# A change to a kernel

A Trainium2 kernel in raw Bass. Each change is traced through the code before it is run; then its result is given, and at the end why.

## The inputs

From the reference program:

~~~python
D_MODEL = 1024
BATCH = 1
SEQ = 1024
DEPTH = 1
CHUNK = 64
QBLOCK = 128
EPS = 1e-6
GLA_HEADS = 4
GLA_DK = 64
GLA_DV = 128
GLA_GATE_RANK = 16
GLA_GATE_NORMALIZER = 16.0
GLA_LOG_GATE_MIN = -1.0
MLA_HEADS = 8
MLA_Q_RANK = 256
MLA_KV_RANK = 128
MLA_NOPE = 64
MLA_ROPE = 32
MLA_V = 64
ROPE_BASE = 10000.0
GLA_QK_W = GLA_HEADS * GLA_DK
GLA_V_W = GLA_HEADS * GLA_DV
D_PROJ = 2 * GLA_QK_W + 2 * GLA_V_W + GLA_GATE_RANK + MLA_Q_RANK + MLA_KV_RANK + MLA_ROPE
D_MIX = GLA_V_W + MLA_HEADS * MLA_V
D_FF = 4 * D_MODEL
kernel_name = 'hymba_gla_mla_sqrelu_chunk_causal'
_drawn_inputs = setup_inputs
def setup_inputs(seed: int = 0) -> dict:
    key = jax.random.key(seed)
    ks = jax.random.split(key, 20)
    f32 = jnp.float32
    def w(k, shape, fan_in):
        return jax.random.normal(k, shape, f32) * fan_in ** -0.5
    def gain(k, shape):
        return 1.0 + 0.05 * jax.random.normal(k, shape, f32)
    x = jax.random.normal(ks[0], (BATCH, SEQ, D_MODEL), f32)
    offset = jax.random.randint(ks[1], (BATCH, 1), 0, 64, dtype=jnp.int32) * CHUNK
    positions = (offset + jnp.arange(SEQ, dtype=jnp.int32)[None, :]).astype(jnp.int32)
    return {
        'x': x,
        'positions': positions,
        'attn_norm': gain(ks[2], (DEPTH, D_MODEL)),
        'w_in': w(ks[3], (DEPTH, D_MODEL, D_PROJ), D_MODEL),
        'w_gate_up': w(ks[4], (DEPTH, GLA_GATE_RANK, GLA_QK_W), GLA_GATE_RANK),
        'b_gate': 0.1 * jax.random.normal(ks[5], (DEPTH, GLA_QK_W), f32),
        'gla_out_norm': gain(ks[6], (DEPTH, GLA_DV)),
        'q_a_norm': gain(ks[7], (DEPTH, MLA_Q_RANK)),
        'w_uq': w(ks[8], (DEPTH, MLA_Q_RANK, MLA_HEADS * (MLA_NOPE + MLA_ROPE)), MLA_Q_RANK),
        'kv_a_norm': gain(ks[9], (DEPTH, MLA_KV_RANK)),
        'w_ukv': w(ks[10], (DEPTH, MLA_KV_RANK, MLA_HEADS * (MLA_NOPE + MLA_V)), MLA_KV_RANK),
        'q_head_norm': gain(ks[11], (DEPTH, MLA_NOPE + MLA_ROPE)),
        'k_head_norm': gain(ks[12], (DEPTH, MLA_NOPE + MLA_ROPE)),
        'w_out': w(ks[13], (DEPTH, D_MIX, D_MODEL), D_MIX),
        'mlp_norm': gain(ks[14], (DEPTH, D_MODEL)),
        'w_up': w(ks[15], (DEPTH, D_MODEL, D_FF), D_MODEL),
        'w_down': w(ks[16], (DEPTH, D_FF, D_MODEL), D_FF),
    }
def setup_inputs(seed=0):
    import zlib
    import numpy as np
    out = dict(_drawn_inputs(seed))
    spreads = {}
    factors = {'b_gate': 15.71,
     'q_a_norm': 8.0,
     'kv_a_norm': 7.91,
     'q_head_norm': 8.0,
     'k_head_norm': 8.0,
     'w_gate_up': 7.217,
     'gla_out_norm': 8.0,
     'mlp_norm': 4.596}
    for name, (base, spread) in spreads.items():
        noise = np.random.default_rng([zlib.crc32(name.encode()), seed]).standard_normal(out[name].shape)
        drawn = base * np.exp(spread * noise) if base else spread * noise
        out[name] = jnp.asarray(drawn.astype(out[name].dtype))
    for name, factor in factors.items():
        out[name] = (out[name] * factor).astype(out[name].dtype)
    return out
~~~

## The kernel

This version passes the check below. Parts that the changes do not touch are left out, as marked.

~~~python
from contextlib import ExitStack
import concourse.bass as bass
from concourse import mybir
F32 = mybir.dt.float32
F32R = mybir.dt.float32r
I32 = mybir.dt.int32
ALU = mybir.AluOpType
ACT = mybir.ActivationFunctionType
AX = mybir.AxisListType
P = 128
T, D, FF = 1024, 1024, 4096
NB = T // P
KT = D // P
W = 512
# ... lines 15 to 17 left out
GH, GDK, GDV, GR = 4, 64, 128, 16
GT = GH * GDK // P
GATE_NORM, LOG_GATE_MIN = 16.0, -1.0
MH, QR, KVR, NOPE, ROPE, MV = 8, 256, 128, 64, 32, 64
DQK = NOPE + ROPE
# ... lines 23 to 40 left out
def layer(nc, x, positions, attn_norm, w_in, w_gate_up, b_gate, gla_out_norm, q_a_norm, w_uq,
# ... lines 42 to 49 left out
    with ctx:
        ctx.enter_context(nc.allow_non_contiguous_dma(reason="gains and positions of a few KB, laid by partition"))
        def sem(name):
            return ctx.enter_context(nc.semaphore(name))
        base = -(-nc.sbuf_base // 64) * 64
        KB = 1024
        def at(name, shape, offset, dt=F32):
            return nc.alloc_sbuf_tensor_at(name, shape, dt, offset=base + offset)
        A, B, X, E, RAW, GB, C = 0, 64 * KB, 128 * KB, 160 * KB, 192 * KB, 200 * KB, 204 * KB
        a_hi = at("a_hi", [P, KT, T], A, F32R)
        a_lo = at("a_lo", [P, KT, T], A + 32 * KB, F32R)
# ... lines 61 to 83 left out
        z_stage = at("z_stage", [P, 2, W], 170 * KB)
        zm = at("zm", [P, NB, ZM], 174 * KB)
        tanh_g = at("tanh_g", [P, W], 188 * KB)
        junk = at("junk", [P, QR], 190 * KB)
        gqk = at("gqk", [P, 2, DQK], GB)
        gn = at("gn", [P, GDV], GB + 768)
        wgate = at("wgate", [GR, GH * GDK], GB + 1280)
        zv = at("zv", [P, NB, W], B)
        zg = at("zg", [P, NB, W], 80 * KB)
        m_p = at("m_p", [P, 2, T], 96 * KB)
        m_v = at("m_v", [P, NB, MH * MV], 128 * KB)
        m_qT = at("m_qT", [DQK, 2, T], 144 * KB)
        m_kT = at("m_kT", [DQK, 2, T], 152 * KB)
        m_pT = at("m_pT", [P, 2, NB, P], 160 * KB)
        g_q, g_k, g_qs, g_ks, g_ke, g_qf = (at(f"g_{name}", [P, 2, GT, P], 168 * KB + 2 * KB * n)
                                            for n, name in enumerate(("q", "k", "qs", "ks", "ke", "qf")))
        sc = at("sc", [P, GH, P], 180 * KB)
# ... lines 101 to 106 stand in the diff
        xs = at("xs", [P, NB, D], X)
        act_hi = at("act_hi", [P, FT, T], E, F32R)
        act_lo = at("act_lo", [P, FT, T], E + 16 * KB, F32R)
        xn2 = at("xn2", [P, 2, D], E + 24 * KB)
        relu = at("relu", [P, 2, W], GB)
        q_d = nc.dram_tensor("q_heads", (MH, DQK, T), F32, kind="Internal").ap()
        k_d = nc.dram_tensor("k_heads", (MH, DQK, T), F32, kind="Internal").ap()
        v_d = nc.dram_tensor("v_heads", (NB, P, MH * MV), F32, kind="Internal").ap()
        z_d = nc.dram_tensor("z_gla", (2, NB, P, W), F32, kind="Internal").ap()
        place = [C]
        def small(name, shape, dt=F32):
            size = 4
            for n in shape[1:]:
                size *= n
            t = at(name, shape, place[0], dt)
            place[0] += -(-size // 32) * 32
            return t
        ident = small("ident", [P, P])
        causal = small("causal", [P, P], I32)
        cos = small("cos", [P, NB, HALF])
        sin = small("sin", [P, NB, HALF])
        pos = small("pos", [P, NB], I32)
        minus_half = small("minus_half", [P, 2 * MH])
        bg = small("bg", [P, GT])
        ga = small("ga", [P, 3])
        ssq = small("ssq", [P, 2, NB])
        rstd = small("rstd", [P, 2, NB])
        decay = small("decay", [P, GT, NB])
        g_ss = small("g_ss", [P, GH])
        g_rs = small("g_rs", [P, GH])
        c_ss = small("c_ss", [P, NB, 2])
        c_rs = small("c_rs", [P, NB, 2])
# ... lines 139 to 146 stand in the diff
            return ps[0:parts, n, :].rearrange("p (h c) -> p h c", c=P)
        x_in = [sem(f"x_in{b}") for b in range(NB)]
        raw_in = [sem(f"raw_in{s}") for s in range(RING)]
        gain_in, consts_in, phase_in, mla_w_in = sem("gain_in"), sem("consts_in"), sem("phase_in"), sem("mla_w_in")
        stored = sem("stored")
        ident_ready, pool_step, dve_step, act_step = sem("ident_ready"), sem("pool_step"), sem("dve_step"), sem("act_step")
        whi_done, wlo_done = sem("whi_done"), sem("wlo_done")
        ssq_ready, rstd_ready, xn_ready = sem("ssq_ready"), sem("rstd_ready"), sem("xn_ready")
        xT_ready, ahi_done, alo_done = sem("xT_ready"), sem("ahi_done"), sem("alo_done")
        z_ready, z_out = sem("z_ready"), sem("z_out")
        gqk_ready = sem("gqk_ready")
        rope_arg, rope_ready = sem("rope_arg"), sem("rope_ready")
        slice_free = sem("slice_free")
        qkT_ready, qkT_out, gateT_ready, gateT_out = sem("qkT_ready"), sem("qkT_out"), sem("gateT_ready"), sem("gateT_out")
        logit_ready, logit_out, softplus_ready = sem("logit_ready"), sem("logit_out"), sem("softplus_ready")
        from_mid, to_last, g_exp = sem("from_mid"), sem("to_last"), sem("g_exp")
        qs_ready, ke_ready, keT_ready, keT_out = sem("qs_ready"), sem("ke_ready"), sem("keT_ready"), sem("keT_out")
        tanh_ready, ones_ready = sem("tanh_ready"), sem("ones_ready")
        scT_ready, sc_ready, sc_zero, kv_ready, state_ready = sem("scT_ready"), sem("sc_ready"), sem("sc_zero"), sem("kv_ready"), sem("state_ready")
        o_ready, osq_ready, g_ss_ready, g_rs_ready, og_ready = sem("o_ready"), sem("osq_ready"), sem("g_ss_ready"), sem("g_rs_ready"), sem("og_ready")
        ogT_ready, g_mix_hi, g_mix_lo, cum_ready = sem("ogT_ready"), sem("g_mix_hi"), sem("g_mix_lo"), sem("cum_ready")
        qf_ready = sem("qf_ready")
        c_ss_ready, c_rs_ready, c_ready = sem("c_ss_ready"), sem("c_rs_ready"), sem("c_ready")
        cT_ready, cT_out, qkv_ready, qkv_out = sem("cT_ready"), sem("cT_out"), sem("qkv_ready"), sem("qkv_out")
        kpe_ready, sq_ready, h_ss_ready, h_rs_ready, qk_ready = sem("kpe_ready"), sem("sq_ready"), sem("h_ss_ready"), sem("h_rs_ready"), sem("qk_ready")
        headT_ready, qT_out, kT_out = sem("headT_ready"), sem("qT_out"), sem("kT_out")
        q_stored, k_stored, v_stored = sem("q_stored"), sem("k_stored"), sem("v_stored")
        z_stored = [sem(f"z_stored{n}") for n in range(2)]
# ... lines 175 to 182 stand in the diff
        block = ctx.enter_context(nc.Block())
        def raw_value(q, k):
# ... lines 185 to 200 stand in the diff
            def piece(q, k, src):
                if not (isinstance(q, int) and q == 0 and k < RING):
                    sp.wait_ge(wlo_done, KT * q + k - RING + 1)
                sp.dma_start(raw[:, k % RING, 0:src.shape[-1]], src).then_inc(raw_in[k % RING], 16)
            def in_piece(q, k):
                if q == 0:
                    piece(0, k, w_in_d[k, :, C_MLA:C_MLA + MLA_W])
                    sp.dma_start(raw[:, k % RING, MLA_W:ZM],
                                 w_in_d[k, :, C_GATE:C_GATE + GR]).then_inc(raw_in[k % RING], 16)
                else:
                    c = (C_V, C_G, C_QK)[q - 1]
# ... lines 212 to 233 stand in the diff
                        in_piece(q + 1, k)
                if q == 0:
                    sp.wait_ge(alo_done, 2 * NB)
                    sp.dma_start(m_uq[:, :, :], w_uq[0].rearrange("(k p) n -> p k n", p=P)).then_inc(mla_w_in, 16)
                    sp.dma_start(m_ukv[:, :], w_ukv[0]).then_inc(mla_w_in, 16)
# ... lines 239 to 242 left out
                        in_piece(q + 1, k)
                else:
# ... lines 245 to 263 stand in the diff
            sp.dma_start(zv[:, :, :], z_d[0].rearrange("b p n -> p b n")).then_inc(zv_in, 16)
            sp.dma_start(zg[:, :, :], z_d[1].rearrange("b p n -> p b n")).then_inc(zg_in, 16)
            for h in range(2, MH):
                head(h)
            sp.wait_ge(pv_done, len(STEPS))
            for b in range(NB):
                sp.dma_start(xs[:, b, :], x_d[b]).then_inc(x_in[b], 16)
# ... lines 271 to 282 left out
            for b in range(NB):
                sp.wait_ge(y_bank_free, 4 + 2 * NB * (FG - 1) + 2 * b + 2)
                sp.dma_start(out_d[b], xs[:, b, :]).then_inc(stored, 16)
            sp.wait_ge(stored, 16 * NB)
        @block.gpsimd
        def _(pool):
            steps = [0]
            def step(ins):
                steps[0] += 1
                ins.then_inc(pool_step, 1)
                pool.wait_ge(pool_step, steps[0])
            def rsqrt(dst, src, n, ready):
                step(pool.tensor_scalar(dst, src, 1.0 / n, EPS, ALU.mult, ALU.add))
                pool.tensor_tensor(dst, dst, minus_half[:, 0:dst.shape[-1]], ALU.pow).then_inc(ready, 1)
# ... lines 297 to 300 left out
            def low_part_at(half, count, k):
                pool.wait_ge(whi_done, count + k + 1)
                pool.tensor_tensor(w_lo[:, half, k, :], raw[:, k % RING, :],
                                   w_hi[:, half, k, :].bitcast(F32), ALU.subtract).then_inc(wlo_done, 1)
# ... lines 305 to 338 left out
            pool.dma_start(gqk[:, 0, :], q_head_norm[0].partition_broadcast(P)).then_inc(phase_in, 16)
            pool.dma_start(gqk[:, 1, :], k_head_norm[0].partition_broadcast(P)).then_inc(phase_in, 16)
            pool.dma_start(gn[:, :], gla_out_norm[0].partition_broadcast(P)).then_inc(phase_in, 16)
            pool.dma_start(wgate[:, :], w_gate_up[0]).then_inc(phase_in, 16)
# ... lines 343 to 353 stand in the diff
                    else:
                        pool.wait_ge(alo_done, 2 * NB)
# ... lines 356 to 362 stand in the diff
            for q in range(IN_GROUPS):
                for b in range(NB):
# ... lines 365 to 369 left out
            pool.wait_ge(kT_out, NB)
            pool.memset(sc[:, :, :], 0.0).then_inc(sc_zero, 1)
            pool.memset(state[:, :, :, :], 0.0).then_inc(sc_zero, 1)
            def decays(c):
                pool.wait_ge(qkT_out, c + 1)
                pool.wait_ge(g_exp, 4 * c + 3)
                pool.tensor_tensor(g_ke[:, c % 2, :, :], g_ke[:, c % 2, :, :], g_k[:, c % 2, :, :],
                                   ALU.mult).then_inc(ke_ready, 1)
                pool.wait_ge(g_exp, 4 * c + 4)
                pool.tensor_tensor(g_qf[:, c % 2, :, :], g_qf[:, c % 2, :, :], g_q[:, c % 2, :, :],
                                   ALU.mult).then_inc(qf_ready, 1)
# ... lines 381 to 384 left out
            for c in range(NB):
                if c >= 1:
                    out_rstd(c - 1)
# ... lines 388 to 393 stand in the diff
                    low_part(q, k)
            for k in range(KT):
# ... lines 396 to 401 left out
            with pool.Fori(1, FG) as g:
                for half in range(2):
                    for k in range(KT):
                        low_part_at(half, KT * (Q_UP + half) + 2 * KT * g, k)
        @block.scalar
        def _(act):
            steps = [0]
            def step(ins):
                steps[0] += 1
                ins.then_inc(act_step, 1)
                act.wait_ge(act_step, steps[0])
            def copy(dst, src, scale=1.0):
                return act.activation(dst, src, ACT.Copy, scale=scale)
            def in_high_part(q, k):
# ... lines 416 to 424 left out
                copy(wi_hi[:, n % SLICES, 0:width], raw[:, k % RING, 0:width]).then_inc(whi_done, 1)
            def high_part(q, k):
                act.wait_ge(raw_in[k % RING], raw_value(q, k))
                copy(w_hi[:, q % 2, k, :], raw[:, k % RING, :]).then_inc(whi_done, 1)
            def high_part_at(half, g, k):
                act.wait_ge(raw_in[k % RING], 16 * (2 * (Q_UP + half) + k // RING + 1) + 32 + 64 * g)
                copy(w_hi[:, half, k, :], raw[:, k % RING, :]).then_inc(whi_done, 1)
            def square_x(r, b):
                if NB * r + b:
                    act.wait_ge(ssq_ready, NB * r + b)
                act.activation(ps[:, 6:8, :].rearrange("p a n -> p (a n)"), (xs if r else x0)[:, b, :], ACT.Square,
                               accum_out=ssq[:, r, b:b + 1]).then_inc(ssq_ready, 1)
            def norm_hi(r, b):
                for j in range(2):
                    n = 2 * (NB * r + b) + j
                    act.wait_ge(xT_ready, n + 1)
                    copy(a_hi[:, 4 * j:4 * j + 4, b * P:(b + 1) * P], bank4(4 + j)).then_inc(ahi_done, 1)
# ... lines 442 to 446 left out
            def behind(s):
                if s == 1:
# ... lines 449 to 462 stand in the diff
                        if b or i:
# ... lines 464 to 470 stand in the diff
                        act.wait_ge(consts_in, 64)
                    act.wait_ge(cT_ready, b + 1)
# ... lines 473 to 483 stand in the diff
                    if b >= 1:
                        act.wait_ge(v_stored, 16 * b)
                    for i in range(2):
                        copy(qk[:, 4 * i:4 * i + 4, :], ps[:, 4 + i, 0:4 * DQK].rearrange("p (h d) -> p h d", d=DQK))
                    for i in range(2):
                        h = 4 * i
                        kv = bank4(6 + i)
                        copy(qk[:, MH + h:MH + h + 4, 0:NOPE], kv[:, :, 0:NOPE])
                        last = copy(v_stage[:, h * MV:(h + 4) * MV].rearrange("p (h d) -> p h d", d=MV), kv[:, :, NOPE:NOPE + MV])
                    last.then_inc(qkv_out, 1)
                    act.wait_ge(qkv_out, b + 1)
                    act.wait_ge(kpe_ready, b + 1)
# ... lines 496 to 503 stand in the diff
                    act.activation(g_cum[:, t, :], g_cum[:, t, :], ACT.Ln, bias=1.0).then_inc(softplus_ready, 1)
            x_square(0)
# ... lines 506 to 523 left out
            for q in range(1, IN_GROUPS):
                for b in range(NB):
                    if q == 2:
# ... lines 527 to 529 left out
                        act.activation(tanh_g[:, :], ps[:, b % 4, :], ACT.Tanh, scale=0.5).then_inc(tanh_ready, 1)
# ... lines 531 to 534 left out
            def gla_exps(c):
# ... lines 536 to 539 left out
                copy(g_k[:, c % 2, :, :], bank4(7)[:, GT:2 * GT, :]).then_inc(qkT_out, 1)
# ... lines 541 to 549 left out
            def gla_mix_hi(c):
                act.wait_ge(ogT_ready, c + 1)
                copy(a_hi[:, 0:GH, c * P:(c + 1) * P], bank4(7)).then_inc(g_mix_hi, 1)
            def gla(c, b):
                if b == 2 and c >= 1:
                    gla_mix_hi(c - 1)
                if b == 4 and c + 1 < NB:
                    act.wait_ge(keT_ready, c + 1)
                    act.wait_ge(sc_ready, 2 * c + 2)
                    copy(ke_tok[:, c, :], ps[:, 7, 2 * P:4 * P]).then_inc(keT_out, 1)
                if b == 6 and c + 1 < NB:
                    gla_exps(c + 1)
                if b == 7:
# ... lines 563 to 565 left out
                    act.activation(osq[:, :, :], bank4(7), ACT.Square).then_inc(osq_ready, 1)
            def exp(i):
                h, b = STEPS[i]
                nk = (b + 1) * P
                act.wait_ge(max_ready, i + 1)
                if i >= 2:
# ... lines 572 to 582 stand in the diff
                act.wait_ge(z_stored[n], 16 * NB)
            gla_exps(0)
            exp(0)
            for i, (h, b) in enumerate(STEPS):
                if i + 1 < len(STEPS):
                    exp(i + 1)
                act.wait_ge(pT_ready, 2 * i + 1)
                if i >= 2:
# ... lines 591 to 602 stand in the diff
                    high_part(q, k)
            act.wait_ge(z_ready, NB * (IN_GROUPS + 1))
# ... lines 605 to 616 left out
            def group(g, last):
                for j in range(2 * FT):
                    f, half = j // 2, j % 2
# ... lines 620 to 622 left out
                    act.activation(relu[:, j % 2, :], ps[:, j % 4, :], ACT.Relu).then_inc(up_bank_free, 1)
# ... lines 624 to 636 left out
        def _(dve):
            steps = [0]
            def step(ins):
                steps[0] += 1
                ins.then_inc(dve_step, 1)
                dve.wait_ge(dve_step, steps[0])
            def stt(out_, in0, scalar, in1, op0, op1):
                return dve.scalar_tensor_tensor(out=out_, in0=in0, scalar=scalar, in1=in1, op0=op0, op1=op1)
            def norm_x(r, b, src, dst):
                dve.wait_ge(rstd_ready, NB * r + b + 1)
                stt(dst, src[:, b, :], rstd[:, r, b:b + 1], gain[:, :], ALU.mult, ALU.mult).then_inc(xn_ready, 1)
            def norm_lo(r, b):
                for j in range(2):
# ... lines 650 to 652 left out
                    dve.tensor_tensor(a_lo[:, 4 * j:4 * j + 4, blk], bank4(4 + j),
                                      a_hi[:, 4 * j:4 * j + 4, blk].bitcast(F32), ALU.subtract).then_inc(alo_done, 1)
# ... lines 655 to 673 left out
            def tile_out(s):
# ... lines 675 to 684 left out
                elif q == 2:
                    dve.wait_ge(phase_in, 64)
# ... lines 687 to 689 left out
                    stt(g4, g4, 0.5, gn[:, :].unsqueeze(1).broadcast_to([P, GH, GDV]), ALU.mult, ALU.mult).then_inc(z_out, 1)
# ... lines 691 to 693 left out
            def head_norms(b):
# ... lines 695 to 708 left out
                c = cos[:, b, :].unsqueeze(1).unsqueeze(1).broadcast_to([P, 2 * MH, 2, HALF])
                s = sin[:, b, :].unsqueeze(1).unsqueeze(1).broadcast_to([P, 2 * MH, 2, HALF])
                dve.tensor_tensor(m_rc[:, :, :, :], pair, c, ALU.mult)
                step(dve.tensor_tensor(m_rs[:, :, :, :], pair, s, ALU.mult))
                dve.tensor_tensor(pair[:, :, 0, :], m_rc[:, :, 0, :], m_rs[:, :, 1, :], ALU.subtract)
                dve.tensor_tensor(pair[:, :, 1, :], m_rs[:, :, 0, :], m_rc[:, :, 1, :], ALU.add).then_inc(qk_ready, 1)
            def gate_sums(t):
                dve.wait_ge(softplus_ready, t + 1)
                if t == 0:
                    dve.wait_ge(ones_ready, 1)
                step(stt(g_log[:, t, :], g_log[:, t, :], 0.0, g_cum[:, t, :], ALU.min, ALU.subtract))
                step(dve.tensor_scalar(g_log[:, t, :], g_log[:, t, :], 1.0 / GATE_NORM, LOG_GATE_MIN, ALU.mult, ALU.max))
                for b in range(NB):
                    blk = slice(b * P, (b + 1) * P)
# ... lines 723 to 750 stand in the diff
            norm_x(0, 0, x0, x0[:, 0, :])
            norm_x(0, 1, x0, x0[:, 1, :])
# ... lines 753 to 773 left out
            def gla_decayed(c):
                dve.wait_ge(qkT_out, c + 1)
                dve.wait_ge(g_exp, 4 * c + 2)
                dve.tensor_tensor(g_qs[:, c % 2, :, :], g_qs[:, c % 2, :, :], g_q[:, c % 2, :, :], ALU.mult).then_inc(qs_ready, 1)
                dve.tensor_tensor(g_ks[:, c % 2, :, :], g_ks[:, c % 2, :, :], g_k[:, c % 2, :, :], ALU.mult).then_inc(qs_ready, 1)
            def gla_mask(c, odd):
# ... lines 780 to 784 left out
                dve.copy_predicated(sc[:, odd::2, :], causal[:, :].unsqueeze(1).broadcast_to([P, GT, P]),
                                    bank4(7)[:, 0:GT, :]).then_inc(sc_ready, 1)
            def gla_state(c):
# ... lines 788 to 792 left out
                for t in range(GT):
                    for s in range(2):
                        rows = slice(s * GDK, (s + 1) * GDK)
# ... lines 796 to 805 left out
            def gla_out(c):
# ... lines 807 to 813 left out
                dve.tensor_tensor(og[:, :, :], og[:, :, :], g4, ALU.mult).then_inc(og_ready, 1)
# ... lines 815 to 831 left out
            def row_max(i):
                h, b = STEPS[i]
                nk = (b + 1) * P
                s = ps[:, 2 * (i % 2):2 * (i % 2) + 2, :].rearrange("p a n -> p (a n)")
                dve.wait_ge(s_ready, i + 1)
                step(dve.memset(s[0:CHUNK, nk - CHUNK:nk], MASKED))
# ... lines 838 to 879 stand in the diff
                dve.wait_ge(z_ready, m + 1)
                if n == 0:
                    dve.wait_ge(x_in[b], 32)
                xh = xs[:, b, n * W:(n + 1) * W]
                dve.tensor_tensor(xh, ps[:, m % 4, :], xh, ALU.add).then_inc(z_out, 1)
# ... lines 885 to 900 left out
            def group(g):
                for j in range(2 * FT):
                    f, half = j // 2, j % 2
                    cols = slice(half * W, (half + 1) * W)
                    dve.wait_ge(acthi_done, 2 * FT * g + j + 1)
                    dve.tensor_tensor(relu[:, j % 2, :], relu[:, j % 2, :], relu[:, j % 2, :],
                                      ALU.mult).then_inc(relu_ready, 1)
# ... lines 908 to 910 left out
                for t in range(2 * NB):
# ... lines 912 to 914 left out
                    dve.tensor_tensor(xh, ps[:, 4 + t % 4, :], xh, ALU.add).then_inc(y_bank_free, 1)
# ... lines 916 to 918 left out
        def _(pe):
            def mm(dst, lhsT, rhs, start, stop):
                return pe.matmul(dst, lhsT, rhs, start=start, stop=stop)
# ... lines 922 to 934 left out
            def in_project(q, b):
# ... lines 936 to 940 left out
                for k in range(KT):
# ... lines 942 to 944 left out
                    last = split_product(ps[:, n % 4, 0:width], a_hi[:, k, blk], a_lo[:, k, blk],
# ... lines 946 to 949 left out
            def project(q, b):
                n = NB * q + b
                blk = slice(b * P, (b + 1) * P)
                pe.wait_ge(z_out, n - 3)
                for k in range(KT):
                    if b == 0:
                        pe.wait_ge(wlo_done, KT * q + k + 1)
                    last = split_product(ps[:, n % 4, :], a_hi[:, k, blk], a_lo[:, k, blk],
# ... lines 958 to 991 stand in the diff
                            mm(ps[:, 4 + j, 0:4 * DQK], m_cT[:, i, :], m_uq[:, i, 4 * j * DQK:4 * (j + 1) * DQK],
                               i == 0, i == QR // P - 1)
# ... lines 994 to 1011 stand in the diff
            pe.wait_ge(ident_ready, 1)
            norm_T(0, 0, x0[:, 0, :])
# ... lines 1014 to 1029 left out
            def gla_scores(c, odd):
                rows = slice(odd * GDK, (odd + 1) * GDK)
# ... lines 1032 to 1034 left out
            def gla(c, b):
# ... lines 1036 to 1063 left out
                if b == 7:
# ... lines 1065 to 1069 left out
                    for t in range(GT):
                        mm(ps[:, 7, 2 * t * GDV:2 * (t + 1) * GDV], g_qf[:, c % 2, t, :], state[:, c % 2, t, :],
                           True, False)
                        for h in (2 * t, 2 * t + 1):
                            last = mm(bank4(7)[:, h, :], sc[:, h, :], zv[:, c, h * GDV:(h + 1) * GDV],
                                      False, h % 2 == 1)
                    last.then_inc(o_ready, 1)
            def scores(i):
                h, b = STEPS[i]
                nk = (b + 1) * P
                if i >= 2:
                    pe.wait_ge(p_ready, i - 1)
                if b == 0:
                    pe.wait_ge(head_in[h % 2], 32 * (h // 2 + 1))
                for c in range(0, nk, W):
                    n = min(W, nk - c)
                    last = mm(ps[:, 2 * (i % 2) + c // W, 0:n], m_qT[:, h % 2, b * P:(b + 1) * P],
                              m_kT[:, h % 2, c:c + n], True, True)
# ... lines 1088 to 1098 stand in the diff
                        last.then_inc(pT_ready, 1 if b >= SECOND else 2)
                if b >= SECOND:
                    last.then_inc(pT_ready, 1)
            def values(i):
                h, b = STEPS[i]
                pe.wait_ge(pT_out, i + 1)
                if b >= SECOND:
# ... lines 1106 to 1121 stand in the diff
            gla_qkT(0)
            scores(0)
            scores(1)
            for i, (h, b) in enumerate(STEPS):
                if i + 2 < len(STEPS):
                    scores(i + 2)
# ... lines 1128 to 1140 stand in the diff
                        norm_T(1, b - 2, xn2[:, b % 2, :])
            norm_T(1, NB - 2, xn2[:, NB % 2, :])
            norm_T(1, NB - 1, xn2[:, (NB - 1) % 2, :])
            def group(g, first):
                for j in range(2 * FT):
                    f, half = j // 2, j % 2
                    cols = slice(half * W, (half + 1) * W)
                    pe.wait_ge(up_bank_free, 2 * FT * g + j + 1)
                    for k in range(KT):
# ... lines 1150 to 1153 left out
                        last = split_product(ps[:, j % 4, :], wh, wl, a_hi[:, k, cols], a_lo[:, k, cols],
# ... lines 1155 to 1192 left out
~~~

## The check

Each version is built for the chip and then run in the instruction-level simulator with its race detector on. The run must end, and the outputs must be finite and agree with the reference within bounds. A version can fail by a data race, a semaphore race, a deadlock, NaN or inf, wrong values, a read of memory that it has not written, or a refusal by the build. The simulator fills memory that was never written with NaN and refuses most reads of bytes that still belong to an earlier tile. The race detector takes semaphore waits and drains, with what follows from them, as order. Queue order serves between TensorE's matmuls and transposes, except in the row-tile case below; on another engine it does not order a compute instruction's write after an earlier compute instruction's read, whatever the distance. It also counts as data races, when nothing orders them, two engines on one PSUM bank and 32-partition quadrant, reads included; two matmuls from different row tiles of one tiling mode into one bank and quadrant; and two Pool instructions in which different Q7 cores both read or both write the same 16 partitions, the cores being counted from each operand's start partition. A wait on an engine's compute instruction covers its earlier compute instructions. Most reads of SBUF or PSUM bytes last written under another tensor's name are refused, padding included.

## Change 1, to the kernel above

~~~diff
--- before.py
+++ after.py
@@ -101,6 +101,7 @@
         state = at("state", [P, 2, GT, 2 * GDV], 182 * KB)
         og = at("og", [P, GH, GDV], 186 * KB)
         osq = at("osq", [P, GH, GDV], 188 * KB)
+        om = at("om", [P, NB, 2 * MV], GB)
         ke_tok = zqk[:, :, 0:GH * GDK]
         w_hi = at("w_hi", [P, 2, KT, W], B, F32R)
         w_lo = at("w_lo", [P, 2, KT, W], B + 32 * KB, F32R)
@@ -139,8 +140,8 @@
         h_ss = small("h_ss", [P, 2 * MH])
         h_rs = small("h_rs", [P, 2 * MH])
         m_nm = small("m_nm", [P, 2])
-        m_sum = small("m_sum", [P, 2])
-        m_rden = small("m_rden", [P, 2])
+        m_sum = small("m_sum", [P, 2, NB])
+        m_rden = small("m_rden", [P, NB])
         assert base + place[0] <= nc.sbuf_usable_end
         ps = ctx.enter_context(nc.psum_tensor("ps", [P, 8, W], F32))
         def bank4(n, parts=P):
@@ -175,8 +176,9 @@
         head_in = [sem(f"head_in{n}") for n in range(2)]
         v_in = [sem(f"v_in{n}") for n in range(2)]
         zv_in, zg_in = sem("zv_in"), sem("zg_in")
-        s_ready, max_ready, p_ready, pn_ready = sem("s_ready"), sem("max_ready"), sem("p_ready"), sem("pn_ready")
+        s_ready, max_ready, p_ready, rden_ready = sem("s_ready"), sem("max_ready"), sem("p_ready"), sem("rden_ready")
         pT_ready, pT_out, pT_out2, pv_done = sem("pT_ready"), sem("pT_out"), sem("pT_out2"), sem("pv_done")
+        om_ready, omT_ready = sem("om_ready"), sem("omT_ready")
         m_mix_hi, m_mix_lo = sem("m_mix_hi"), sem("m_mix_lo")
         up_ready, up_bank_free, relu_ready = sem("up_ready"), sem("up_bank_free"), sem("relu_ready")
         acthi_done, actlo_done, y_ready, y_bank_free = sem("acthi_done"), sem("actlo_done"), sem("y_ready"), sem("y_bank_free")
@@ -185,16 +187,20 @@
             n = 2 * q + k // RING + 1
             return 16 * n + (16 * (k // RING + 1) if isinstance(q, int) and q == 0 else 32)
         Q_UP = IN_GROUPS + OUT_GROUPS
-        def prep(s, first):
-            b = (s - first) // 3
-            return b if (s - first) % 3 == 0 and 0 <= b < NB else None
+        START = [NB - 2 + 5 * b // 2 for b in range(NB)]
+        LATENTS, LATENTS_T, HEADS, HEAD_NORMS, HEADS_T = 0, 1, 2, 3, 6
+        def prep(s, stage):
+            return START.index(s - stage) if s - stage in START else None
+        GATE_T, LOGITS = NB + 1, (NB + 3, NB + 8)
         STEPS = [(h, b) for h in range(MH) for b in range(NB)]
         SECOND = NB // 2
         def seconds(i):
             return SECOND * (i // NB) + max(0, i % NB - SECOND)
-        def head_out(h, half):
-            rows = slice((h % 2) * MV, (h % 2 + 1) * MV)
-            return rows, GH + h // 2, slice(half * W, (half + 1) * W)
+        def mix_due(h, b):
+            return (h // 2 - 1, b - 1) if h % 2 == 0 and h >= 2 and b in (1, 2) else None
+        def mix_part(p, half):
+            last = p == MH // 2 - 1
+            return GH + p, slice(half * W, (half + 1) * W), 4 if last and half else 5
         POOL_CONSTS = 4
         @block.sync
         def _(sp):
@@ -212,22 +218,36 @@
                     piece(q, k, w_in_d[k, :, c:c + W])
             for k in range(KT):
                 in_piece(0, k)
+            def head(h):
+                if h >= 2:
+                    sp.wait_ge(s_ready, NB * (h - 1))
+                sp.dma_start(m_qT[:, h % 2, :], q_d[h]).then_inc(head_in[h % 2], 16)
+                sp.dma_start(m_kT[:, h % 2, :], k_d[h]).then_inc(head_in[h % 2], 16)
             def stores(s):
                 if NB <= s < 3 * NB:
                     n = s - NB
                     sp.wait_ge(z_out, s + 1)
                     sp.dma_start(z_d[n // NB, n % NB], z_stage[:, n % 2, :]).then_inc(z_stored[n % 2], 16)
-                b = prep(s, 8)
+                b = prep(s, HEADS)
                 if b is not None:
                     sp.wait_ge(qkv_out, b + 1)
                     sp.dma_start(v_d[b], v_stage[:, :]).then_inc(v_stored, 16)
-                b = prep(s, 10)
+                b = prep(s, HEADS_T)
                 if b is not None:
                     blk = slice(b * P, (b + 1) * P)
                     sp.wait_ge(qT_out, b + 1)
                     sp.dma_start(q_d[:, :, blk].rearrange("h d t -> d h t"), q_stage[:, :, :]).then_inc(q_stored, 16)
                     sp.wait_ge(kT_out, b + 1)
                     sp.dma_start(k_d[:, :, blk].rearrange("h d t -> d h t"), k_stage[:, :, :]).then_inc(k_stored, 16)
+                if s == START[-1] + HEADS_T:
+                    sp.wait_ge(q_stored, 16 * NB)
+                    sp.wait_ge(k_stored, 16 * NB)
+                    sp.wait_ge(v_stored, 16 * NB)
+                    head(0)
+                    for n in range(2):
+                        half = slice(n * NB // 2, (n + 1) * NB // 2)
+                        sp.dma_start(m_v[:, half, :], v_d[half].rearrange("b p n -> p b n")).then_inc(v_in[n], 16)
+                    head(1)
             for q in range(IN_GROUPS):
                 if q + 1 < IN_GROUPS:
                     for k in range(RING + 2):
@@ -245,19 +265,6 @@
                     for k in range(RING):
                         piece(IN_GROUPS, k, w_out_d[0, k])
                 stores(NB * q + NB - 1)
-            def head(h):
-                if h >= 2:
-                    sp.wait_ge(s_ready, NB * (h - 1))
-                sp.dma_start(m_qT[:, h % 2, :], q_d[h]).then_inc(head_in[h % 2], 16)
-                sp.dma_start(m_kT[:, h % 2, :], k_d[h]).then_inc(head_in[h % 2], 16)
-            sp.wait_ge(q_stored, 16 * NB)
-            sp.wait_ge(k_stored, 16 * NB)
-            sp.wait_ge(v_stored, 16 * NB)
-            head(0)
-            for n in range(2):
-                half = slice(n * NB // 2, (n + 1) * NB // 2)
-                sp.dma_start(m_v[:, half, :], v_d[half].rearrange("b p n -> p b n")).then_inc(v_in[n], 16)
-            head(1)
             sp.wait_ge(z_ready, NB * IN_GROUPS)
             for n in range(2):
                 sp.wait_ge(z_stored[n], 16 * NB)
@@ -343,11 +350,11 @@
             pool.wait_ge(phase_in, 64)
             pool.tensor_scalar(gqk[:, 0, :], gqk[:, 0, :], SCALE, None, ALU.mult).then_inc(gqk_ready, 1)
             def behind(s):
-                b = prep(s, 6)
+                b = prep(s, LATENTS)
                 if b is not None:
                     pool.wait_ge(c_ss_ready, 2 * b + 2)
                     rsqrt(c_rs[:, b, :], c_ss[:, b, :], 1.0, c_rs_ready)
-                b = prep(s, 7)
+                b = prep(s, LATENTS_T)
                 if b is not None:
                     if b >= 2:
                         pool.wait_ge(headT_ready, 2 * (b - 1))
@@ -356,7 +363,7 @@
                     pool.wait_ge(z_out, b + 1)
                     pool.tensor_copy(m_qk[:, b % 2, MH:2 * MH, NOPE:DQK],
                                      zm[:, b, QR + KVR:MLA_W].unsqueeze(1).broadcast_to([P, MH, ROPE])).then_inc(kpe_ready, 1)
-                b = prep(s, 9)
+                b = prep(s, HEAD_NORMS)
                 if b is not None:
                     pool.wait_ge(h_ss_ready, b + 1)
                     rsqrt(h_rs[:, :], h_ss[:, :], 1.0, h_rs_ready)
@@ -388,6 +395,7 @@
                 if c + 1 < NB:
                     decays(c + 1)
             out_rstd(NB - 1)
+            pool.wait_ge(omT_ready, MH)
             pool.dma_start(gain[:, :], mlp_norm[0].partition_broadcast(P)).then_inc(gain_in, 16)
             for q in range(IN_GROUPS, Q_UP):
                 for k in range(KT):
@@ -449,14 +457,14 @@
                     act.wait_ge(rope_arg, 1)
                     act.activation(sin[:, :, :], sin[:, :, :], ACT.Sin).then_inc(rope_ready, 1)
                     act.activation(cos[:, :, :], cos[:, :, :], ACT.Sin).then_inc(rope_ready, 1)
-                b = prep(s, 10)
+                b = prep(s, HEADS_T)
                 if b is not None:
                     act.wait_ge(headT_ready, 2 * b + 1)
                     if b >= 1:
                         act.wait_ge(q_stored, 16 * b)
                     copy(q_stage[:, 0:4, :], bank4(4, DQK))
                     copy(q_stage[:, 4:8, :], bank4(5, DQK)).then_inc(qT_out, 1)
-                b = prep(s, 6)
+                b = prep(s, LATENTS)
                 if b is not None:
                     act.wait_ge(z_out, b + 1)
                     for i, (c, n) in enumerate(((0, QR), (QR, KVR))):
@@ -464,7 +472,7 @@
                             act.wait_ge(c_ss_ready, 2 * b + i)
                         act.activation(junk[:, 0:n], zm[:, b, c:c + n], ACT.Square, scale=float(n) ** -0.5,
                                        accum_out=c_ss[:, b, i:i + 1]).then_inc(c_ss_ready, 1)
-                b = prep(s, 7)
+                b = prep(s, LATENTS_T)
                 if b is not None:
                     if b == 0:
                         act.wait_ge(alo_done, 2 * NB)
@@ -473,11 +481,11 @@
                     for i in range(3):
                         last = copy(m_cT[:, i, :], ps[:, 4, i * P:(i + 1) * P], ga[:, i:i + 1])
                     last.then_inc(cT_out, 1)
-                if s == 9:
+                if s == GATE_T:
                     act.wait_ge(gateT_ready, 1)
                     for i in range(2):
                         copy(zgateT[:, i * W:(i + 1) * W], ps[0:GR, 5 + i, :]).then_inc(gateT_out, 1)
-                b = prep(s, 8)
+                b = prep(s, HEADS)
                 if b is not None:
                     qk = m_qk[:, b % 2, :, :]
                     act.wait_ge(qkv_ready, b + 1)
@@ -496,8 +504,8 @@
                     if b >= 1:
                         act.wait_ge(qk_ready, b)
                     act.activation(m_sq[:, :, :], qk, ACT.Square, scale=float(DQK) ** -0.5).then_inc(sq_ready, 1)
-                if s in (13, 16):
-                    t = (s - 13) // 3
+                if s - 1 in LOGITS:
+                    t = LOGITS.index(s - 1)
                     act.wait_ge(logit_out, 2 * t + 2)
                     step(act.activation(g_cum[:, t, :], g_log[:, t, :], ACT.Abs))
                     step(act.activation(g_cum[:, t, :], g_cum[:, t, :], ACT.Exp, scale=-1.0))
@@ -572,11 +580,11 @@
                     act.wait_ge(pT_ready, 2 * (i - 1))
                 act.activation(m_p[:, i % 2, 0:nk], ps[:, 2 * (i % 2):2 * (i % 2) + 2, :].rearrange("p a n -> p (a n)")[:, 0:nk],
                                ACT.Exp, bias=m_nm[:, i % 2:i % 2 + 1],
-                               accum_out=m_sum[:, i % 2:i % 2 + 1]).then_inc(p_ready, 1)
-            def mla_mix_hi(h, half):
-                rows, k, cols = head_out(h, half)
-                act.wait_ge(pv_done, NB * h + 4 * half + 4)
-                copy(a_hi[rows, k, cols], ps[rows, 6, :]).then_inc(m_mix_hi, 1)
+                               accum_out=m_sum[:, h % 2, b:b + 1]).then_inc(p_ready, 1)
+            def mla_mix_hi(p, half):
+                k, cols, bank = mix_part(p, half)
+                act.wait_ge(omT_ready, 2 * p + half + 1)
+                copy(a_hi[:, k, cols], ps[:, bank, :]).then_inc(m_mix_hi, 1)
             act.wait_ge(cum_ready, GT)
             act.wait_ge(v_stored, 16 * NB)
             for n in range(2):
@@ -591,12 +599,11 @@
                     act.wait_ge(pv_done, i - 1)
                 n = min(b + 1, 4)
                 copy(m_pT[:, i % 2, 0:n, :], bank4(4)[:, 0:n, :]).then_inc(pT_out, 1)
-                if b == 4:
-                    mla_mix_hi(h, 0)
-                if b == 0 and h >= 1:
-                    mla_mix_hi(h - 1, 1)
+                if mix_due(h, b):
+                    mla_mix_hi(*mix_due(h, b))
                 gla(h, b)
-            mla_mix_hi(MH - 1, 1)
+            for half in range(2):
+                mla_mix_hi(MH // 2 - 1, half)
             gla_mix_hi(NB - 1)
             for q in range(IN_GROUPS, Q_UP):
                 for k in range(KT):
@@ -723,28 +730,28 @@
                     last = dve.tensor_tensor_scan(g_cum[:, t, blk], ones[:, :], g_log[:, t, blk], 0.0, ALU.mult, ALU.add)
                 last.then_inc(cum_ready, 1)
             def behind(s):
-                b = prep(s, 10)
+                b = prep(s, HEADS_T)
                 if b is not None:
                     dve.wait_ge(headT_ready, 2 * b + 2)
                     if b >= 1:
                         dve.wait_ge(k_stored, 16 * b)
                     dve.tensor_copy(k_stage[:, 0:4, :], bank4(6, DQK))
                     dve.tensor_copy(k_stage[:, 4:8, :], bank4(7, DQK)).then_inc(kT_out, 1)
-                b = prep(s, 6)
+                b = prep(s, LATENTS)
                 if b is not None:
                     dve.wait_ge(c_rs_ready, b + 1)
                     dve.tensor_scalar(zm[:, b, 0:QR], zm[:, b, 0:QR], c_rs[:, b, 0:1], None, ALU.mult)
                     dve.tensor_scalar(zm[:, b, QR:QR + KVR], zm[:, b, QR:QR + KVR], c_rs[:, b, 1:2], None,
                                       ALU.mult).then_inc(c_ready, 1)
-                if s in (12, 15):
-                    t = (s - 12) // 3
+                if s in LOGITS:
+                    t = LOGITS.index(s)
                     for i in range(2):
                         dve.wait_ge(logit_ready, 2 * t + i + 1)
                         dve.tensor_scalar(g_log[:, t, i * W:(i + 1) * W], ps[:, 5 + i, :], bg[:, t:t + 1], None,
                                           ALU.add).then_inc(logit_out, 1)
-                if s in (14, 17):
-                    gate_sums((s - 14) // 3)
-                b = prep(s, 9)
+                if s - 2 in LOGITS:
+                    gate_sums(LOGITS.index(s - 2))
+                b = prep(s, HEAD_NORMS)
                 if b is not None:
                     head_norms(b)
             dve.wait_ge(gain_in, 16)
@@ -838,42 +845,45 @@
                 if i >= 2:
                     dve.wait_ge(p_ready, i - 1)
                 dve.tensor_reduce(m_nm[:, i % 2:i % 2 + 1], s[:, 0:nk], AX.X, ALU.max, negate=True).then_inc(max_ready, 1)
-            def normalise(i):
-                h, b = STEPS[i]
-                nk = (b + 1) * P
-                dve.wait_ge(p_ready, i + 1)
-                step(dve.reciprocal(m_rden[:, i % 2:i % 2 + 1], m_sum[:, i % 2:i % 2 + 1]))
-                dve.tensor_scalar(m_p[:, i % 2, 0:nk], m_p[:, i % 2, 0:nk], m_rden[:, i % 2:i % 2 + 1], None,
-                                  ALU.mult).then_inc(pn_ready, 1)
-            def mla_mix_lo(h, half):
-                rows, k, cols = head_out(h, half)
-                dve.wait_ge(m_mix_hi, 2 * h + half + 1)
-                dve.tensor_tensor(a_lo[rows, k, cols], ps[rows, 6, :], a_hi[rows, k, cols].bitcast(F32),
+            def head_out(h):
+                dve.wait_ge(p_ready, NB * (h + 1))
+                if h >= 1:
+                    dve.wait_ge(om_ready, h)
+                dve.reciprocal(m_rden[:, :], m_sum[:, h % 2, :]).then_inc(rden_ready, 1)
+                dve.wait_ge(rden_ready, h + 1)
+                dve.wait_ge(pv_done, NB * (h + 1))
+                if h >= 2:
+                    dve.wait_ge(omT_ready, 2 * (h // 2))
+                dve.tensor_tensor(om[:, :, (h % 2) * MV:(h % 2 + 1) * MV], ps[:, 6, :].rearrange("p (b v) -> p b v", b=NB),
+                                  m_rden[:, :].unsqueeze(2).broadcast_to([P, NB, MV]), ALU.mult).then_inc(om_ready, 1)
+            def mla_mix_lo(p, half):
+                k, cols, bank = mix_part(p, half)
+                dve.wait_ge(m_mix_hi, 2 * p + half + 1)
+                dve.tensor_tensor(a_lo[:, k, cols], ps[:, bank, :], a_hi[:, k, cols].bitcast(F32),
                                   ALU.subtract).then_inc(m_mix_lo, 1)
             dve.wait_ge(z_stored[1], 16 * NB)
             gla_decays(0)
             gla_decayed(0)
             row_max(0)
             row_max(1)
-            normalise(0)
             for i, (h, b) in enumerate(STEPS):
                 if i + 2 < len(STEPS):
                     row_max(i + 2)
-                if i + 1 < len(STEPS):
-                    normalise(i + 1)
                 if b >= SECOND:
                     dve.wait_ge(pT_ready, 2 * i + 2)
                     if i >= 2:
                         dve.wait_ge(pv_done, i - 1)
                     dve.tensor_copy(m_pT[:, i % 2, 4:b + 1, :], bank4(5)[:, 0:b - 3, :]).then_inc(pT_out2, 1)
-                if b == SECOND:
-                    mla_mix_lo(h, 0)
                 if b == 0 and h >= 1:
-                    mla_mix_lo(h - 1, 1)
+                    head_out(h - 1)
+                if mix_due(h, b):
+                    mla_mix_lo(*mix_due(h, b))
                 gla(h, b)
-            mla_mix_lo(MH - 1, 1)
             gla_sums(NB - 1)
+            head_out(MH - 1)
+            mla_mix_lo(MH // 2 - 1, 0)
             gla_out(NB - 1)
+            mla_mix_lo(MH // 2 - 1, 1)
             gla_lo(NB - 1)
             def residual(n, b):
                 m = NB * (IN_GROUPS + n) + b
@@ -958,34 +968,40 @@
                                          w_hi[:, q % 2, k, :], w_lo[:, q % 2, k, :], k == 0, k == KT - 1)
                 last.then_inc(z_ready, 1)
             def behind(s):
-                b = prep(s, 10)
+                b = prep(s, HEADS_T)
                 if b is not None:
                     pe.wait_ge(qk_ready, b + 1)
-                    pe.wait_ge(gateT_out, 2)
-                    if s >= 12:
-                        pe.wait_ge(logit_out, 2 if s < 15 else 4)
+                    pe.wait_ge(qkv_out, min(b + 2, NB))
+                    if b in (0, 2):
+                        pe.wait_ge(logit_out, b + 2)
+                    if b == NB - 1:
+                        pe.wait_ge(qT_out, b)
+                        pe.wait_ge(kT_out, b)
                     for i in range(2 * MH):
                         last = pe.transpose(bank4(4 + i // 4, DQK)[:, i % 4, :], m_qk[:, b % 2, i, :], ident[:, :])
                         if i % MH == MH - 1:
                             last.then_inc(headT_ready, 1)
-                b = prep(s, 7)
+                b = prep(s, LATENTS_T)
                 if b is not None:
                     pe.wait_ge(c_ready, b + 1)
                     if b == 0:
                         pe.wait_ge(alo_done, 2 * NB)
                     else:
                         pe.wait_ge(qkv_out, b)
-                        pe.wait_ge(qT_out, b)
+                    if b >= 2:
+                        pe.wait_ge(qT_out, b - 1)
                     for i in range(3):
                         last = pe.transpose(ps[:, 4, i * P:(i + 1) * P], zm[:, b, i * P:(i + 1) * P], ident[:, :])
                     last.then_inc(cT_ready, 1)
-                b = prep(s, 8)
+                b = prep(s, HEADS)
                 if b is not None:
                     if b == 0:
                         pe.wait_ge(mla_w_in, 32)
                         pe.wait_ge(ssq_ready, NB)
+                    elif b == 1:
+                        pe.wait_ge(gateT_out, 2)
                     else:
-                        pe.wait_ge(kT_out, b)
+                        pe.wait_ge(kT_out, b - 1)
                     pe.wait_ge(cT_out, b + 1)
                     for j in range(2):
                         for i in range(QR // P):
@@ -994,18 +1010,19 @@
                     for j in range(2):
                         last = mm(ps[:, 6 + j, :], m_cT[:, 2, :], m_ukv[:, j * W:(j + 1) * W], True, True)
                     last.then_inc(qkv_ready, 1)
-                if s == 9:
+                if s == GATE_T:
                     pe.wait_ge(z_out, NB)
                     pe.wait_ge(qkv_out, 1)
                     for b in range(NB):
                         last = pe.transpose(bank4(5 + b // 4, GR)[:, b % 4, :], zm[:, b, MLA_W:ZM], ident[:, :])
                     last.then_inc(gateT_ready, 1)
-                if s in (12, 15):
-                    t = (s - 12) // 3
-                    pe.wait_ge(qkv_out, t + 2)
-                    pe.wait_ge(qT_out, t + 1)
-                    pe.wait_ge(kT_out, t + 1)
-                    pe.wait_ge(phase_in, 64)
+                if s in LOGITS:
+                    t = LOGITS.index(s)
+                    pe.wait_ge(qkv_out, 2 * t + 2)
+                    if t == 0:
+                        pe.wait_ge(phase_in, 64)
+                    else:
+                        pe.wait_ge(kT_out, 2)
                     for i in range(2):
                         mm(ps[:, 5 + i, :], wgate[:, t * P:(t + 1) * P], zgateT[:, i * W:(i + 1) * W],
                            True, True).then_inc(logit_ready, 1)
@@ -1088,11 +1105,13 @@
                 last.then_inc(s_ready, 1)
             def p_transposes(i):
                 h, b = STEPS[i]
-                pe.wait_ge(pn_ready, i + 1)
+                pe.wait_ge(p_ready, i + 1)
                 if i >= 1:
                     pe.wait_ge(pT_out, i)
-                if seconds(i):
+                if b >= SECOND and seconds(i):
                     pe.wait_ge(pT_out2, seconds(i))
+                if b == SECOND and h >= 2:
+                    pe.wait_ge(m_mix_lo, 2 * (h // 2))
                 for c in range(b + 1):
                     last = pe.transpose(bank4(4 + c // 4)[:, c % 4, :], m_p[:, i % 2, c * P:(c + 1) * P], ident[:, :])
                     if c == min(b, 3):
@@ -1106,16 +1125,25 @@
                     pe.wait_ge(pT_out2, seconds(i) + 1)
                 if i == 0:
                     pe.wait_ge(v_in[0], 16)
-                if b == SECOND:
+                if i == SECOND:
                     pe.wait_ge(v_in[1], 16)
-                    pe.wait_ge(m_mix_lo, 2 * h + 1)
                 if b == 0 and h >= 1:
-                    pe.wait_ge(m_mix_lo, 2 * h)
-                rows, _, _ = head_out(h, 0)
-                dst = ps[rows, 6, (b % 4) * P:(b % 4 + 1) * P]
+                    pe.wait_ge(om_ready, h)
                 for c in range(b + 1):
-                    last = mm(dst, m_v[:, c, h * MV:(h + 1) * MV], m_pT[:, i % 2, c, :], c == 0, c == b)
+                    last = mm(ps[:, 6, b * MV:(b + 1) * MV], m_pT[:, i % 2, c, :], m_v[:, c, h * MV:(h + 1) * MV],
+                              c == 0, c == b)
                 last.then_inc(pv_done, 1)
+            def mix_T(p, half):
+                pe.wait_ge(om_ready, 2 * p + 2)
+                pe.wait_ge(pT_out2, seconds(2 * NB * (p + 1)))
+                _, _, bank = mix_part(p, half)
+                if bank == 4:
+                    pe.wait_ge(pT_out, len(STEPS))
+                elif p or half:
+                    pe.wait_ge(m_mix_lo, 2 * p + half)
+                for j in range(4):
+                    last = pe.transpose(bank4(bank)[:, j, :], om[:, 4 * half + j, :], ident[:, :])
+                last.then_inc(omT_ready, 1)
             pe.wait_ge(z_out, NB * IN_GROUPS)
             pe.wait_ge(qT_out, NB)
             pe.wait_ge(kT_out, NB)
@@ -1128,13 +1156,17 @@
                 p_transposes(i)
                 if i >= 1:
                     values(i - 1)
+                if mix_due(h, b):
+                    mix_T(*mix_due(h, b))
                 gla(h, b)
             values(len(STEPS) - 1)
+            for half in range(2):
+                mix_T(MH // 2 - 1, half)
             gla(NB, 2)
             for n in range(NH):
                 for b in range(NB):
                     if n == 0:
-                        pe.wait_ge(m_mix_lo, 2 * MH - 1 if b < SECOND else 2 * MH)
+                        pe.wait_ge(m_mix_lo, MH - 1 if b < NB // 2 else MH)
                         pe.wait_ge(g_mix_lo, NB)
                     project(IN_GROUPS + n, b)
                     if n == NH - 1 and b >= 2:
~~~

### Trace

1. Hunks in order.
   - `om` [P, NB, 2*MV] at GB: 8*128*4 = 4096 bytes, the whole of GB..C (200 to 204 KB).
   - `m_sum` becomes [P,2,NB] (64 B), `m_rden` [P,NB] (32 B); each was 8 B rounded to 32, so growth is 32 B.
   - `pn_ready` goes; `rden_ready`, `om_ready`, `omT_ready` arrive.
   - `START`, stage offsets, `GATE_T`, `LOGITS`, `mix_due` and `mix_part` replace the old schedule.
   - Sync: `head` and the first loads move into `stores`.
   - Pool: stage names; a wait on `omT_ready` before the gain DMA.
   - Scalar: stages; `m_sum` index; mix copy from bank 5 or 4.
   - Vector: stages; `normalise` goes, `head_out` comes, plus mix order.
   - Tensor: stages with new waits; `values` swaps operands into bank 6; `mix_T`.

2. Schedule. START[b] = 6 + 5b//2: 6, 8, 11, 13, 16, 18, 21, 23. LATENTS at START, T at +1 (7,9,12,14,17,19,22,24), HEADS at +2 (8,10,13,15,18,20,23,25), NORMS at +3 (9,11,14,16,19,21,24,26), HEADS_T at +6 (12,14,17,19,22,24,27,29). GATE_T = 9, LOGITS = 11, 16; `s - 2` gives gate_sums at 13 and 18. The projection has IN_GROUPS groups; `C_V, C_G, C_QK` give q = 1..3, so s runs to 31 and step 29 is reached.

3. LATENTS needs `z_out >= b+1`: block b leaves at slot b; START[b] >= b. `zm` serves. Does the vector `behind` at LATENTS wait on later work? Rstd comes from Pool in the same slot. No cycle.

4. Tensor banks 4 to 7, in program order within a slot (HEADS_T first, then LATENTS_T, HEADS, GATE_T, LOGITS):
   s7 T0; s8 H0; s9 T1, GATE; s10 H1; s11 LOGIT0; s12 HT0, T2; s13 H2; s14 HT1, T3; s15 H3; s16 LOGIT1; s17 HT2, T4; s18 H4; s19 HT3, T5; s20 H5; s22 HT4, T6; s23 H6; s24 HT5, T7; s25 H7; s27 HT6; s29 HT7.
   T1 (bank 4) waits `qkv_out >= 1`, so H0 is out. GATE (5, 6) waits the same. H1 (4 to 7) waits `gateT_out` 2 and `cT_out` 2. LOGIT0 (5, 6) waits `qkv_out` 2. HT0 waits `qkv_out` 2 and `logit_out` 2. T2 waits `qT_out` 1 (bank 4 out). H2 waits `kT_out` 1 and `cT_out` 3, whose scalar copy follows T2, which followed `qT_out` 1; bank 5 is closed.

5. HT1 waits `qkv_out` 3; T3 waits `qT_out` 2; H3 `kT_out` 2. LOGIT1 waits `qkv_out` 4 and `kT_out` 2. HT2 waits `logit_out` 4 and `qkv_out` 4. HT3 `qkv_out` 5: H4 is at 18, HT3 at 19. HT4 (22) `qkv_out` 6: H5 at 20. HT5 (24) needs 7: H6 at 23. HT6 (27) needs 8: H7 at 25. HT7 waits `qT_out` 7 and `kT_out` 7. Every reuse of a bank is covered.

6. Could an engine's own order inside `behind` deadlock? Scalar order: HEADS_T, LATENTS, LATENTS_T, GATE_T, HEADS, logits. At s=9 T1 copy precedes the gate copy, as on Tensor. At s=12 scalar does HT0 out, T2 out, then softplus 0 after `logit_out` 2 (s=11 on Vector). At s=17 the same for t=1. Vector: HEADS_T, LATENTS, LOGITS, sums, NORMS. At s=11, LATENTS(2) waits on scalar's squares, then logits, then head_norms(1). At s=16 LATENTS(4), LOGIT1, NORMS(3). LOGIT1 on Tensor waits `qkv_out` 4, scalar slot 15. At 18 gate_sums(1) needs softplus from 17. At s=13 gate_sums(0) needs softplus from 12. Scalar's `qkv_out` path includes `kpe_ready` from Pool at LATENTS_T, one slot earlier. No cycle.

7. Double-buffered `m_qk[:, b % 2]`. HEADS(b) on scalar writes the slot read by HT(b-2). HEADS(2) at 13, HT0 at 12; H2's matmul waits `kT_out` 1, so `qkv_ready` 3 carries it. HEADS(3) at 15, HT1 at 14: `kT_out` 2. General b holds. Pool's rope write waits `headT_ready >= 2*(b-1)`: b=2 needs 2, HT0 complete. Pool reaches LATENTS_T(2) at s=12, and HT0 sits before T2. Pool does NORMS(1) at 11, earlier, so HT1 does not wait on that rope write. `m_sq` waits `qk_ready >= b`: NORMS(b-1) is one slot or more before HEADS(b). `h_ss`, `h_rs` are single, serialised by that chain on Vector; head_norms's inner lines are left out.
   `m_cT` single: T(b+1) copy versus H(b) matmuls: T(b+1) waits `qkv_out` b+1. `v_stage`: `v_stored` 16*b, stored at HEADS. `q_stage`, `k_stage` wait their stores at HEADS_T.

8. Sync order: `stores` follows the `z_out >= s+1` wait, then v, then q/k. Every store is after its producer by slot. At s=29, `head(0)`, the `m_v` loads and `head(1)` write `m_qT` at 144 to 152 KB, `m_kT` 152 to 160, and `m_v` at 128 to 144. What lives there in the projection? The slices' home is in omitted lines, so the question is what could still be live at s=29. `m_v`, `m_qT`, `m_kT` are loaded behind `q_stored`, `k_stored` and `v_stored` at 16*NB, so all stage-6 work is finished. One set that could remain is the weight slices that `in_project` reads at s=30 and 31. The loads into B still wait for `z_ready, NB * IN_GROUPS`, which fits slices in B. The placement itself is not printed, so this stays a small residue.

9. GB. `om` covers `gqk`, `gn`, `wgate`. `gqk` is read by Vector before `qk_ready`; `gn` before the `z_out` of q=2; `wgate` by Tensor before `logit_ready`. The first `om` write waits `pv_done >= 8`, and Tensor reaches that only after `z_out, NB * IN_GROUPS` and `kT_out, NB`, so all are ordered. Afterwards Pool waits `omT_ready` 8 before the gain DMA: the 2*4 transposes are the last `om` readers. Space: smalls sum to 2048 + 800 = 2848 B, so 204 KB + 2848 = 211744 B before `base`, against about 212992; growth is 32 B.

10. `m_sum[:, h % 2, b]`. exp of head h+2 overwrites what `head_out(h)` reads. exp(8(h+2)) waits `max_ready` 8(h+2)+1, from a row_max issued at trip 8(h+2)-2, far after `head_out(h)` at trip 8(h+1). Vector's increment covers its earlier reciprocal. `m_rden` waits `om_ready, h` before rewriting, and `rden_ready` separates reciprocal from its use, the same-engine hazard the Trainium skill describes for Vector statistics.

11. `values`. lhsT is `m_pT[:, i%2, c, :]` (keys by queries), rhs `m_v` (keys by 64): output 128 queries by 64, at columns 64b of bank 6; 8*64 = 512 fills it. Does each `start` spoil earlier columns? It clears bits, not data, by the Trainium skill's PSUM page, and earlier groups are complete. Bank 6 is read by `head_out` after `pv_done` 8(h+1); values(8(h+1)) waits `om_ready, h+1`. Closed. The multiplication takes one PSUM tensor and one SBUF operand: legal on Vector.

12. Deadlock at a head boundary, h=1, i=8. Vector: row_max(10) needs scores(10), which waits `p_ready` 9, from exp(8), whose row_max ran at trip 6. Then `head_out(0)` waits `pv_done` 8. Tensor in trip 8: scores(10), p_transposes(8) on `p_ready` 9 and `pT_out` 8, values(7) on `pT_out2` 4 (Vector trip 7). So it moves. Tensor trip 9 then has values(8) waiting `om_ready` 1. No cycle.

13. `mix_T`. Trip (2,1): p=0, half 0, `om_ready` 2 and `pT_out2 >= seconds(16) = 8`: all bank 5 copies out. Transposes fill bank 5; scalar waits `omT_ready` 1, Vector waits `m_mix_hi` 1, so the two readers do not collide. Trip (2,2): half 1 waits `m_mix_lo` 1. p_transposes at (2,4) is the next bank 5 writer and waits `m_mix_lo` 2; at (3,4) also 2. For h=4, it waits 4. `head_out(2)` overwrites `om` after `omT_ready` 2. Layout: om's 128 columns become rows (h%2)*64+v of tile GH+p, columns 512*half+128*j, as the old `head_out` placed them.

14. Tail. Tensor: values(63), mix_T(3,0) in bank 5 waiting `m_mix_lo` 6 and `seconds(64) = 32`, mix_T(3,1) in bank 4 waiting `pT_out` 64, then gla(NB, 2). Vector: gla_sums(7), head_out(7), mix_lo 7, gla_out(7), mix_lo 8. gla_sums(7) depends on gla(7,7), issued before. Pool does `out_rstd(NB - 1)` before its `omT_ready` wait. Projection waits `m_mix_lo` 7 for b<4, that is 2*3+1, and 8 after.

15. `normalise` took with it a `p_ready` wait on Vector and `pn_ready` on Tensor. p_transposes(i) now waits `p_ready` i+1 directly, the writer of `m_p`. m_p reuse waits `pT_ready, 2*(i-1)`. Whether omitted gla lines leaned on the lost ordering is not visible; their printed parts carry named semaphores.

16. Forecast. No printed line breaks. The riskiest new access is bank 5's sharing between `mix_T` and p_transposes, closed by `pe.wait_ge(m_mix_lo, 2 * (h // 2))`. Residual risk lies in the earlier loads at s=29 and in omitted gla waits. A pass is expected.

Verdict before the run: it passes the check (chance of passing: 80 in 100).

### Result

The version passed the check.

## Why change 1 passed

A near version failed with a data race:

~~~text
PsumBankConflict: PSUM bank conflict (core 0): PE WRITE(ps) and the earlier Activation READ(ps) both use PSUM bank 4, partitions 0-31, and nothing orders them: the earlier instruction is Activation instruction #191 and engine PE is only synchronized with Activation instructions through #190.
Prior Instruction I-1368 : ACT Activation wait:S[q_stored]>=96 out=[dt.float32@q_stage_71_set:[[1024, 96], [1, 512]]] in=[dt.float32@ps_set+2048:[[4096, 96], [1, 512]], 0, 1, 0] func=ActivationFunctionType.Copy 
[cut]
~~~

From that version to this one (the hunks that bear on the fault; 6 others are left out):

~~~diff
--- before.py
+++ after.py
@@ -974,4 +975,7 @@
                     if b in (0, 2):
                         pe.wait_ge(logit_out, b + 2)
+                    if b == NB - 1:
+                        pe.wait_ge(qT_out, b)
+                        pe.wait_ge(kT_out, b)
                     for i in range(2 * MH):
                         last = pe.transpose(bank4(4 + i // 4, DQK)[:, i % 4, :], m_qk[:, b % 2, i, :], ident[:, :])
~~~

The easiest place to break is the reuse of banks 4 to 7 by the last head transposes. With `START` at 6, 8, 11, 13, 16, 18, 21, 23, the transposes run at slots 12, 14, 17, 19, 22, 24, 27, 29. For earlier blocks, other work on Tensor sits between or beside two of them and carries the wait: block 6 at 27 follows `LATENTS_T` of block 7 at 24 (`qT_out` 6) and `HEADS` of block 7 at 25 (`kT_out` 6). Between 27 and 29 nothing does. Only `if b == NB - 1:` with `pe.wait_ge(qT_out, b)` and `pe.wait_ge(kT_out, b)`, 7 each, orders it. In the kernel before the change, block 7's latents stage waited `qT_out` 7 and its heads stage `kT_out` 7, ahead of those transposes.

The near version lacks those two waits. Its message names an Activation read of bank 4 into `q_stage`, waiting `q_stored>=96`, which is 16*6: block 6's first copy. The Tensor writer is cut from the message; likely it is block 7's transpose, since the next bank 4 writer stands behind `pe.wait_ge(qT_out, NB)`. The rule comes from the check and the PSUM skill page: two engines on one bank and quadrant must be ordered. `mix_T` uses bank 5, and bank 4 for the last half, behind its own waits.

On a chip. No chip run of this version is shown, and a pass in the simulator leaves that open.

The trace in hindsight. The forecast was right, and step 5 decided it: "HT7 waits `qT_out` 7 and `kT_out` 7" is the line the near version lacked. Step 16 ranked bank 5 riskier, but the near version failed on bank 4.

Step 6 is false in "Scalar's `qkv_out` path includes `kpe_ready`": `last.then_inc(qkv_out, 1)` stands before `act.wait_ge(kpe_ready, b + 1)`, so within its own block that wait gates the squares and not `qkv_out`. Step 9 is false in "the 2*4 transposes": eight `mix_T` calls make 32 transposes.

Steps 7, 8, 14 and 15 rested partly on left-out lines (`head_norms`, slice placement, `gla_sums`, gla waits); the pass settles those for the check only.

To carry over. When a change respaces pipeline stages that share PSUM banks, check the last blocks too: a bank's reuse may have been ordered only by another stage's wait that no longer falls between the two uses.
